# A change to a kernel

A Trainium2 kernel in raw Bass. Each change is traced through the code before it is run; then its result is given, and at the end why.

## The inputs

From the reference program:

~~~python
D_MODEL = 1024
BATCH = 1
SEQ = 512
DEPTH = 2
RET_WIDTH = D_MODEL // 2
RET_HEAD_DIM = 64
RET_HEADS = RET_WIDTH // RET_HEAD_DIM
DIFF_WIDTH = D_MODEL - RET_WIDTH
DIFF_HEAD_DIM = 64
DIFF_V_DIM = 2 * DIFF_HEAD_DIM
DIFF_HEADS = DIFF_WIDTH // DIFF_V_DIM
MIX_WIDTH = RET_WIDTH + DIFF_WIDTH
D_IN_PROJ = 4 * RET_WIDTH + 3 * DIFF_WIDTH
D_FF = -(-8 * D_MODEL // (3 * 256)) * 256
CHUNK = 128
Q_BLOCK = 128
EPS = 1e-6
CTX_LEN = 256
GRID_W = 64
N_MIXERS = 3
HEAD_DIM = 64
N_HEADS = D_MODEL // HEAD_DIM
N_KV_HEADS = max(1, N_HEADS // 4)
NA_WIN_H = 8
NA_WIN_W = 16
NA_QCOLS = 16
NA_KCOLS = NA_QCOLS + NA_WIN_W
SWA_RADIUS = 128
ROPE_THETA = 10000.0
D_FF_2 = ((8 * D_MODEL // 3 + 127) // 128) * 128
CONV_W = 3
RMS_EPS = 1e-6
NEG_INF = -1e30
N_LAYERS_NA = (DEPTH + N_MIXERS - 1) // N_MIXERS
N_LAYERS_SWA = (DEPTH + N_MIXERS - 2) // N_MIXERS
N_LAYERS_GA = (DEPTH + N_MIXERS - 3) // N_MIXERS
_drawn_inputs = setup_inputs
def setup_inputs(seed=0):
    out = dict(first_inputs(seed))
    for name, value in second_inputs(seed + 1).items():
        if name != "x":
            out[name + "_2"] = value
    return out
def setup_inputs(seed=0):
    import zlib
    import numpy as np
    out = dict(_drawn_inputs(seed))
    spreads = {}
    factors = {'ret_norm_g': 4.442,
     'dq_norm_g': 4.166,
     'dk_norm_g': 4.032,
     'lambda_q1': 2.861,
     'diff_norm_g': 3.921,
     'ffn_norm_g': 2.939,
     'ctx_2': 3.268,
     'b_mod_2': 3.475,
     'g_attn_2': 8.0,
     'g_ffn_2': 8.0,
     'na_g_q_2': 8.0,
     'na_g_k_2': 8.0,
     'na_rpb_2': 8.0,
     'swa_g_q_2': 8.0,
     'swa_g_k_2': 21.518,
     'swa_sink_2': 8.0,
     'ffn_conv_b_2': 8.0}
    for name, (base, spread) in spreads.items():
        noise = np.random.default_rng([zlib.crc32(name.encode()), seed]).standard_normal(out[name].shape)
        drawn = base * np.exp(spread * noise) if base else spread * noise
        out[name] = jnp.asarray(drawn.astype(out[name].dtype))
    for name, factor in factors.items():
        out[name] = (out[name] * factor).astype(out[name].dtype)
    return out
~~~

## The kernel

This version passes the check below. Parts that the changes do not touch are left out, as marked.

~~~python
from contextlib import ExitStack
import concourse.bass as bass
from concourse import mybir
import numpy as np
P = 128
D = 1024
KT = D // P
S = 512
C = 256
T2 = S + C
DEPTH = 2
HD = 64
D_FF = 2816
FT = D_FF // P
FH = FT // 2
# ... lines 16 to 21 left out
CTX_AT = S + 2
# ... lines 23 to 29 left out
def _small(name, width):
    SMALL[name] = (sum(w for _, w in SMALL.values()), width)
# ... lines 32 to 34 left out
    ("sink", 16), ("conv", DEPTH * 2 * FT * 4), ("g2_attn", DEPTH * KT * 2), ("g2_ffn", DEPTH * KT * 2),
    ("b_mod", DEPTH * 48 * 2),
):
    _small(_name, _width)
NSMALL = sum(w for _, w in SMALL.values())
IDENT, MEAN64, MEAN128, MEAN1024, ROT = range(5)
# ... lines 41 to 47 stand in the diff
def lo_part(ph, k):
    tiles = POOL_TILES[ph["kind"]]
    if k in tiles:
        return True, ph["h_pool0"] + tiles.index(k) + 1
    return False, ph["h_dve0"] + [t for t in range(KT) if t not in tiles].index(k) + 1
def schedule():
    phases, count = [], {"unit": 0, "norm": 0, "hn": 0, "glu": 0, "conv": 0, "h": 0, "h_pool": 0, "h_dve": 0}
# ... lines 55 to 65 left out
    def proj(weight, first, units, T, tile0, func="copy"):
# ... lines 67 to 117 left out
    for ph, after in zip(phases, phases[1:]):
# ... lines 119 to 123 left out
    for n, ph in enumerate(phases):
# ... lines 125 to 133 left out
def segments(T, at=S):
    segs = [(0, 0, S, 0)]
    if T == T2:
        segs.append((S, at, C, 1))
    return segs
def _f_y(n):
    return 2 * (n + 1) if n < 4 else 8 + (n - 3)
def build(nc, d, out):
    phases = schedule()
    total_units = phases[-1]["unit0"]
    with ExitStack() as stack:
        def sem(name):
            return stack.enter_context(nc.semaphore(name))
# ... lines 147 to 156 left out
        def sb(name, shape, dt=F32):
            t = at(top[0], shape, dt, name)
            top[0] += nbytes(shape)
            return t
# ... lines 161 to 175 left out
        w_raw = [sb(f"w_raw{i}", [P, UNIT]) for i in range(2)]
        w_hi = [sb(f"w_hi{i}", [P, UNIT], F32R) for i in range(2)]
        w_lo = [sb(f"w_lo{i}", [P, UNIT], F32R) for i in range(2)]
        small = sb("small", [P, NSMALL])
        mats = sb("mats", [P, 5, P])
        mod = sb("mod", [P, DEPTH, 6, KT, 2])
        gs = sb("gs", [P, DEPTH, 2, KT, 2])
        mod_sum = sb("mod_sum", [P, 2])
        zero1 = sb("zero1", [P, 1])
        eps1 = sb("eps1", [P, 1])
# ... lines 186 to 191 stand in the diff
        top[0] += wide_size
        temp_at = top[0]
        temp_size = 4 * nbytes([P, 4 + ACTW])
        top[0] += temp_size
        assert top[0] <= nc.sbuf_usable_end, (top[0], nc.sbuf_usable_end)
        wide = Area(wide_at, wide_size)
        proj = wide("proj", [P, 24, T2])
        proj1 = at(wide_at, [P, 28, S], F32, "proj1")
        wide = Area(wide_at, wide_size)
        a_hi = wide("a_hi", [P, FH, ACTW], F32R)
        a_lo = wide("a_lo", [P, FH, ACTW], F32R)
        wide = Area(wide_at, wide_size)
# ... lines 204 to 210 stand in the diff
        wide = Area(wide_at + nbytes([P, 28, S]), wide_size - nbytes([P, 28, S]))
        mod_w = wide("mod_w", [P, D])
        mod_junk = wide("mod_junk", [P, D])
        silu_c = wide("silu_c", [P, 2, D])
        temp = Area(temp_at, temp_size)
        u_pad = [temp(f"u_pad{i}", [P, 4 + ACTW]) for i in range(2)]
        conv_y = [temp(f"conv_y{i}", [P, ACTW]) for i in range(2)]
        temp = Area(temp_at, temp_size)
        n_sq = [temp(f"n_sq{i}", [P, T2]) for i in range(2)]
# ... lines 220 to 226 stand in the diff
        f_r = [temp(f"f_r{i}", [P, S]) for i in range(2)]
        temp = Area(temp_at, temp_size)
        r_dpos, r_dneg = temp("r_dpos", [P, STRIP]), temp("r_dneg", [P, STRIP])
        temp = Area(temp_at, temp_size)
        glu_g = temp("glu_g", [P, S])
        glu_a = temp("glu_a", [P, S])
# ... lines 233 to 257 left out
        s_band = area("s_band", [P, 9 * P])
        s_nsink = area("s_nsink", [P, 16])
        wide = Area(wide_at + nbytes([P, 12, T2]), wide_size - nbytes([P, 12, T2]))
        s_cos, s_sin = wide("s_cos", [P, S]), wide("s_sin", [P, S])
        s_t1, s_t2 = ([wide(f"s_t{n}{i}", [P, S]) for i in range(2)] for n in (1, 2))
# ... lines 263 to 268 stand in the diff
        ready = sem("ready")
        w_loaded = [sem(f"w_loaded{i}") for i in range(2)]
        w_hi_ready = sem("w_hi_ready")
        w_lo_ready = sem("w_lo_ready")
        mm_done = sem("mm_done")
        acc_free = sem("acc_free")
        mod_loaded, mod_step, mod_kept = sem("mod_loaded"), sem("mod_step"), sem("mod_kept")
# ... lines 276 to 288 stand in the diff
        f_sq_ready, f_sum, f_std, f_recip = sem("f_sq_ready"), sem("f_sum"), sem("f_std"), sem("f_recip")
        f_y_ready = sem("f_y_ready")
        tab = {k: sem("tab_" + k) for k in ("retention", "diff", "na", "swa", "rope")}
        sems = {}
        for k, stage in (("r", "retention"), ("d", "diff"), ("n", "neighbour")):
            sems[k] = {n: sem(f"{stage}_{n}") for n in (
                "staged_act", "staged_dve", "v_turned", "v_kept", "scored", "biased", "negmax",
                "exped", "recip", "probs", "turned", "kept", "summed", "evacuated", "bias", "mask_arg")}
        s_scored, s_biased, s_exped, s_recip = sem("s_scored"), sem("s_biased"), sem("s_exped"), sem("s_recip")
        s_probs, s_turned, s_kept, s_values = sem("s_probs"), sem("s_turned"), sem("s_kept"), sem("s_values")
        s_taken, s_v_turned, s_v_kept, s_sunk = sem("s_taken"), sem("s_v_turned"), sem("s_v_kept"), sem("s_sunk")
        rope_mm, rope_a, rope_b, rope_out = sem("rope_mm"), sem("rope_a"), sem("rope_b"), sem("rope_out")
        rpb_loaded, ctx_in = sem("rpb_loaded"), sem("ctx_in")
        stored = sem("stored")
        block = stack.enter_context(nc.Block())
        def begin(eng, names, others=()):
# ... lines 305 to 316 left out
        def pairs(eng, ph, body, peel=False):
            begin_, end = ph.get("pairs", (0, ph["units"] // 2))
            if begin_ == 0 and (ph["unit0"] == 0 or peel):
                body(0, ph["unit0"] == 0)
                begin_ = 1
            if end - begin_ == 1:
                body(begin_, False)
            elif end > begin_:
                with eng.Fori(begin_, end) as i:
                    body(i, False)
# ... lines 327 to 332 left out
        def mat(i):
            return mats[:, i, :]
        N_INPUTS = 16 * 2
        @block.sync
        def _(sp):
            sp.wait_ge(x_in[2], 16)
            def weights(ph):
                u0 = ph["unit0"]
                def body(i, first):
# ... lines 342 to 354 left out
            for ph in ahead(phases):
                if ph["kind"] == "proj" and ph["func"] == "silu":
                    sp.wait_ge(hn_out, ph["hn0"])
                    sp.dma_start(r_dpos[:], d["dist"][0]).then_inc(tab["retention"], 16)
                    sp.dma_start(r_dneg[:], d["dist"][1]).then_inc(tab["retention"], 16)
                if ph.get("weight") == "swa_qkv" and ph["first"] == 8:
                    sp.wait_ge(n_xn_ready, KT * ph["norm0"])
# ... lines 362 to 387 left out
        def _(pool):
            def split(ph):
                u0, cols = ph["unit0"], ph["K"] * P
                def body(i, first):
# ... lines 392 to 396 left out
            def na_bias(ph):
                q = sems["n"]
                pool.wait_ge(tab["na"], 16)
                def tables(j, first):
                    pool.wait_ge(rpb_loaded, j * 16 + 16)
                    for hd in range(2):
                        if not first:
                            pool.wait_ge(q["biased"], BEGUN + j * 12 + (6 * hd + 4 - 12))
                        for kind, off in enumerate((16, 8, 0)):
                            strip = n_rpb[:, hd, :].rearrange("p (r u) -> p r u", u=48)
                            pool.tensor_tensor(
# ... lines 408 to 410 left out
                                ALU.add).then_inc(q["bias"], 1)
# ... lines 412 to 414 left out
            def rope(ph):
                pool.wait_ge(tab["rope"], 32)
                for n in range(ROPE_TILES):
                    pool.wait_ge(hn_out, ph["hn0"] - ROPE_TILES + n + 1)
                    if n >= 2:
                        pool.wait_ge(rope_out, n - 1)
                    pool.tensor_tensor(s_t2[n % 2][:], proj[:, n, 0:S], s_cos[:], ALU.mult).then_inc(rope_b, 1)
            def lo_tiles(ph, source, T):
                for k in POOL_TILES[ph["kind"]]:
                    pool.wait_ge(h_hi_ready, 8 * ph["h0"] + k + 1)
# ... lines 425 to 432 left out
                    lo_tiles(ph, lambda k: n_xn[k % 4][:, 0:ph["T"]], ph["T"])
# ... lines 434 to 436 left out
                    lo_tiles(ph, lambda k: proj[:, k, 0:ph["T"]], ph["T"])
# ... lines 438 to 440 left out
        def _(pe):
            def tile_ready(ph, k):
                if ph["K"] == FH:
                    pe.wait_ge(a_lo_ready, BEGUN + ph["glu0"] + ph["conv0"] - FH + k + 1)
                elif ph["fresh"]:
                    wait_lo(pe, ph["fresh"], k)
            def unit(ph, i, par, first, beside=None):
                u0, K = ph["unit0"], ph["K"]
                hidden = ph["K"] == FH
                hi, lo = (h_hi, h_lo) if not hidden else (b_hi, b_lo) if u0 < MOD_UNITS else (a_hi, a_lo)
                segs = segments(ph["T"], CTX_AT if hidden else S)
                pe.wait_ge(w_lo_ready, i * 2 + (u0 + par + 1))
                if not first:
                    pe.wait_ge(acc_free, i * 2 + (u0 + par - 1))
                for k in range(K):
                    if isinstance(i, int) and i + par == 0:
                        tile_ready(ph, k)
                    for w, r, begin, end in ((w_hi, hi, k == 0, False), (w_hi, lo, False, False),
                                             (w_lo, hi, False, k == K - 1)):
                        for to, frm, n, _ in segs:
                            last = pe.matmul(acc[par][:, to:to + n], w[par][:, k * P:k * P + P],
                                             r[:, k, frm:frm + n], start=begin, stop=end)
                    if k == K - 1:
                        last.then_inc(mm_done, 1)
                    if beside is not None:
                        beside(K * par + k)
            def rotate(ph, n):
                pe.wait_ge(hn_out, ph["hn0"] - ROPE_TILES + n + 1)
# ... lines 469 to 510 stand in the diff
                    for k in range(KT):
                        pe.wait_ge(n_sq_ready, k + 1)
                        add_up(n_sq[k % 2], k == 0, k == KT - 1).then_inc(n_sum, 1)
                else:
                    pe.wait_ge(n_added, KT * n0)
# ... lines 516 to 521 stand in the diff
                pe.wait_ge(acc_free, ph["unit0"])
                with pe.Fori(0, 4) as j:
                    pe.wait_ge(q["staged_act"], j * 1 + (5 * l + 1))
                    pe.wait_ge(q["staged_dve"], j * 2 + (10 * l + 2))
                    def turn_v():
                        for t in range(4):
                            last = pe.transpose(bank(0)[:, t * P:t * P + P], r_v[:, t * P:t * P + P], mat(IDENT))
# ... lines 529 to 627 left out
            def na(ph):
                q = sems["n"]
                with pe.Fori(0, 8) as j:
# ... lines 631 to 667 left out
                    def values(t):
# ... lines 669 to 672 left out
                        if b < 4:
                            o = bank(2 + 4 * hd)[:, b * P:b * P + P]
                            tiles = [KEY_COL[b] // 8, KEY_COL[b] // 8 + 2, 7, 8]
                        else:
                            o = bank(3 + 4 * hd)[:, (b - 4) * P:(b - 3) * P]
                            tiles = [7, 8]
# ... lines 679 to 692 left out
            def swa(ph):
# ... lines 694 to 720 left out
                def turn(s):
# ... lines 722 to 726 left out
                    for hd in range(2):
                        for c in range(5 if 0 < s % 4 < 3 else 4):
                            at_ = (5 * hd + c) * P
                            last = pe.transpose(ps[:, at_:at_ + P], s_s[s % 3][:, hd, c * P:c * P + P], mat(IDENT))
                    last.then_inc(s_turned, 1)
                def values(s):
# ... lines 733 to 736 left out
                    tiles = list(range(max(b - 1, 0), min(b + 2, 4))) + [4, 5]
# ... lines 738 to 754 left out
            for ph in phases:
# ... lines 756 to 764 left out
                elif kind == "retention":
                    pe.wait_ge(hn_out, ph["hn0"])
# ... lines 767 to 771 left out
                elif kind == "na":
                    pe.wait_ge(hn_out, ph["hn0"])
# ... lines 774 to 777 left out
        def _(act):
            begin(act, ("kept",))
            for q in range(4):
                act.dma_start(xT[:, 2 * q:2 * q + 2, 0:S], d["x"][:, 2 * q:2 * q + 2, :]).then_inc(x_in[q], 16)
                if q == 0:
                    act.dma_start(mats[:], d["mats"]).then_inc(constants_in, 16)
# ... lines 784 to 786 left out
            def row(ap):
                return ap.rearrange("p (a n) -> p a n", a=1)
            def hi_part(par, loads, K):
                act.wait_ge(w_loaded[par], loads)
                act.activation(w_hi[par][:, 0:K * P], w_raw[par][:, 0:K * P], ACT.Copy).then_inc(w_hi_ready, 1)
# ... lines 792 to 798 left out
            def units_of(ph, body, peel=0):
# ... lines 800 to 802 left out
                def pair(i, K):
                    def split(par):
                        if K is not None:
                            hi_part(par, i * 16 + (8 * u0 + 32), K)
                    body(i, split)
# ... lines 808 to 815 left out
            def resid(ph):
                T, n0 = ph["norm_T"], ph["norm0"]
                if T == T2:
                    act.wait_ge(ctx_in, 16)
                def body(i, split):
                    for par in range(2):
                        act.wait_ge(mm_done, i * 2 + (ph["unit0"] + par + 1))
                        split(par)
                        if T is not None:
                            act.wait_ge(acc_free, i * 2 + (ph["unit0"] + par + 1))
                            if not (isinstance(i, int) and i == 0):
                                act.wait_ge(n_added, i * 2 + (KT * (n0 - 1) + par))
# ... lines 828 to 830 left out
            def norm(ph):
                n0, T = ph["norm0"], ph["T"]
                if n0 == 0:
                    for k in range(KT):
                        act.wait_ge(x_in[k // 2], 16)
                        if k >= 2:
                            act.wait_ge(n_sum, k - 1)
                        act.activation(n_sq[k % 2][:, 0:T], xT[:, k, 0:T], ACT.Square).then_inc(n_sq_ready, 1)
                    for par in range(2):
                        hi_part(par, 16, KT)
                else:
                    act.activation(stats[:, 20:21], eps1[:], ACT.Sqrt).then_inc(table_in, 1)
# ... lines 843 to 849 stand in the diff
                        act.activation(h_hi[:, k, 0:T], n_xn[k % 4][:, 0:T], ACT.Copy).then_inc(h_hi_ready, 1)
                        continue
                    for to, _, w, c in segments(T):
                        shift = mod[:, ph["layer"], 0 if ph["which"] == "attn" else 3, k, c:c + 1]
                        last = act.activation(h_hi[:, k, to:to + w], n_xn[k % 4][:, to:to + w], ACT.Identity,
                                              bias=shift)
                    last.then_inc(h_hi_ready, 1)
            def take_out(ph):
                def body(i, split):
                    for par in range(2):
                        act.wait_ge(mm_done, i * 2 + (ph["unit0"] + par + 1))
                        dst = proj1 if ph["T"] == S and ph["weight"] == "w_in" else proj
                        if ph["weight"] == "na_qkv":
                            act.activation(by_columns(proj[:, bass.ds(i * 2 + (ph["tile0"] + par), 1), 0:S]),
                                           from_rows(acc[par][:, 0:S]), ACT.Copy)
                            act.activation(proj[:, bass.ds(i * 2 + (ph["tile0"] + par), 1), S:T2],
                                           row(acc[par][:, S:T2]), ACT.Copy).then_inc(acc_free, 1)
# ... lines 867 to 872 left out
                units_of(ph, body)
            def head_norm(ph):
                T, h0 = ph["T"], ph["hn0"]
                dst = proj1 if ph["weight"] == "w_in" else proj
                def square(i, par):
                    act.wait_ge(acc_free, i * 2 + (ph["unit0"] + par + 1))
                    act.activation(row(hn_sq[par][:, 0:T]), dst[:, bass.ds(i * 2 + (ph["tile0"] + par), 1), 0:T],
# ... lines 880 to 890 stand in the diff
                        split(par)
                        square(i, par)
                        if par:
                            root(i, 0)
                        elif not (isinstance(i, int) and i == 0):
                            root(i - 1, 1)
                units_of(ph, body, peel=1 if h0 else 2)
                root(ph["units"] // 2 - 1, 1)
            def glu(ph):
                act.wait_ge(acc_free, ph["unit0"])
                def body(f, split):
# ... lines 902 to 907 left out
                    act.activation(b_hi[:, dyn(f), :], row(glu_a[:]), ACT.Copy).then_inc(glu_hi, 1)
                units_of(ph, body)
            def conv(ph):
                n0, T = ph["conv0"], ph["T"]
                W = ACTW if T == T2 else S
                act.wait_ge(acc_free, ph["unit0"])
                def body(f, split):
                    for par in range(2):
                        act.wait_ge(mm_done, f * 2 + (ph["unit0"] + par + 1))
                        split(par)
                        act.wait_ge(conv_step, BEGUN + f * 7 + 7 * n0)
# ... lines 919 to 921 left out
                    act.wait_ge(conv_step, BEGUN + f * 7 + (7 * n0 + 6))
                    act.activation(conv_y[1][:, 0:W], conv_y[1][:, 0:W], ACT.Silu).then_inc(conv_gate, 1)
                    act.wait_ge(conv_step, BEGUN + f * 7 + (7 * n0 + 7))
                    act.activation(a_hi[:, dyn(f), 0:W], row(conv_y[0][:, 0:W]), ACT.Copy).then_inc(conv_hi, 1)
                units_of(ph, body)
            def retention(ph):
                q, l = sems["r"], ph["layer"]
                def stage(j, scored):
                    act.wait_ge(q["scored"], scored)
                    act.activation(row(r_q[:]), proj1[:, bass.ds(j + 8, 1), :], ACT.Copy).then_inc(q["staged_act"], 1)
                def mask(j, hd):
                    act.wait_ge(q["mask_arg"], BEGUN + j * 4 + (20 * l + 2 * hd + 2))
                    act.activation(r_mask[hd][:], r_mask[hd][:], ACT.Exp).then_inc(q["bias"], 1)
# ... lines 935 to 937 left out
                with act.Fori(0, 4) as j:
                    act.wait_ge(q["v_turned"], BEGUN + j + (4 * l + 1))
                    act.wait_ge(q["summed"], BEGUN + j * 8 + 32 * l)
                    act.activation(r_vs[:].rearrange("p t n -> p (t n)"), bank(0), ACT.Copy).then_inc(q["v_kept"], 1)
# ... lines 942 to 944 left out
            def diff(ph):
# ... lines 946 to 961 left out
                def stage(j, scored):
                    act.wait_ge(q["scored"], scored)
                    act.activation(row(d_q[:]), proj1[:, dyn(j), :], ACT.Copy).then_inc(q["staged_act"], 1)
                def head(j, first):
                    act.wait_ge(q["biased"], BEGUN + j * 8 + 32 * l)
                    act.activation(d_bias[:], d_dist[:], ACT.Copy, scale=dcol("slope", j)).then_inc(q["bias"], 1)
# ... lines 968 to 998 left out
            def fin1(ph):
# ... lines 1000 to 1002 left out
                def square(n):
# ... lines 1004 to 1028 left out
            def na(ph):
# ... lines 1030 to 1034 left out
                with act.Fori(0, 8) as j:
# ... lines 1036 to 1043 left out
                    def exp(t):
                        w = S if t % 6 < 4 else C
                        act.wait_ge(q["negmax"], j * 12 + (t + 1))
                        act.activation(n_s[t % 3][:, 0:w], n_s[t % 3][:, 0:w], ACT.Exp,
                                       bias=stats[:, 3 + t % 3:4 + t % 3],
# ... lines 1049 to 1064 left out
            def swa(ph):
# ... lines 1066 to 1073 left out
                def exp(s):
                    w, at_ = width(s) + 1, 6 * (s % 3)
                    for hd in range(2):
                        act.wait_ge(s_biased, 2 * s + hd + 1)
                        act.activation(s_s[s % 3][:, hd, 0:w], s_s[s % 3][:, hd, 0:w], ACT.Exp,
                                       bias=stats[:, at_ + hd:at_ + hd + 1], scale=-1.0,
# ... lines 1080 to 1100 left out
            for ph in phases:
# ... lines 1102 to 1124 left out
                elif kind == "na":
                    act.wait_ge(hn_out, ph["hn0"])
# ... lines 1127 to 1134 left out
        def _(dve):
            def row(ap):
                return ap.rearrange("p (a n) -> p a n", a=1)
            begin(dve, ("biased", "evacuated", "mask_arg", "probs"), (conv_step, a_lo_ready))
            dve.memset(zero1[:], 0.0).then_inc(ready, 1)
            dve.memset(eps1[:], EPS).then_inc(ready, 1)
            dve.memset(lgam[:, DEPTH * 16:], 0.0).then_inc(ready, 1)
            dve.wait_ge(ready, 3)
            def setup():
                dve.wait_ge(loaded, N_INPUTS)
                for l in range(DEPTH):
                    for m in range(2):
# ... lines 1147 to 1149 left out
                        dve.tensor_tensor_reduce(lam_prod[:], lam_vec[:, 4 * l + 2 * m, :], lam_vec[:, 4 * l + 2 * m + 1, :],
                                                 1.0, 0.0, ALU.mult, ALU.add, lam[:, n:n + 1]).then_inc(lam_step, 1)
# ... lines 1152 to 1161 left out
                dve.tensor_scalar(col("g_na", 0, 8), col("g_na", 0, 8), HD ** -0.5, None, ALU.mult).then_inc(lam_step, 1)
                dve.tensor_scalar(col("g_swa", 0, 8), col("g_swa", 0, 8), HD ** -0.5, None, ALU.mult).then_inc(lam_step, 1)
                dve.tensor_scalar(lgam[:], lgam[:], -1.0, None, ALU.mult).then_inc(lam_step, 1)
# ... lines 1165 to 1184 left out
            def modulation_end():
# ... lines 1186 to 1190 left out
                for l in range(DEPTH):
                    for w, name in enumerate(("g2_attn", "g2_ffn")):
                        dve.scalar_tensor_tensor(
                            out=gs[:, l, w].rearrange("p k c -> p (k c)"),
                            in0=mod[:, l, 1 + 3 * w].rearrange("p k c -> p (k c)"), scalar=1.0,
                            in1=col(name, 16 * l, 16), op0=ALU.add, op1=ALU.mult).then_inc(mod_ready, 1)
                dve.wait_ge(mod_ready, 5)
            def norm(ph):
                n0, T, g = ph["norm0"], ph["T"], ph["h0"]
                w_i = 0 if ph["which"] == "attn" else 1
# ... lines 1201 to 1208 stand in the diff
                    if k >= 4:
                        wait_lo(dve, ph, k - 4)
                    for to, _, w, c in segments(T):
                        gain = col("g_" + ph["which"], KT * ph["layer"] + k) if ph["block"] == 1 else \
# ... lines 1213 to 1219 stand in the diff
                        for to, _, w, c in segments(T):
                            last = dve.tensor_scalar(n_xn[k % 4][:, to:to + w], n_xn[k % 4][:, to:to + w],
                                                     shift(k, c), None, ALU.add)
                    last.then_inc(n_xn_ready, 1)
                def lo(k):
                    dve.wait_ge(h_hi_ready, KT * g + k + 1)
                    for to, _, w, c in segments(T):
                        last = dve.scalar_tensor_tensor(
                            out=h_lo[:, k, to:to + w], in0=n_xn[k % 4][:, to:to + w],
# ... lines 1229 to 1240 left out
            def head_norm(ph):
                T, h0 = ph["T"], ph["hn0"]
# ... lines 1243 to 1245 left out
                def take(i, par):
                    dve.wait_ge(mm_done, i * 2 + (ph["unit0"] + par + 1))
                    if ph["weight"] == "na_qkv":
                        dve.tensor_copy(by_columns(dst[:, bass.ds(i * 2 + (ph["tile0"] + par), 1), 0:S]),
                                        from_rows(acc[par][:, 0:S]))
                        dve.tensor_copy(dst[:, bass.ds(i * 2 + (ph["tile0"] + par), 1), S:T2],
# ... lines 1252 to 1280 stand in the diff
                    dve.wait_ge(ctx_in, 16)
                if T is not None:
                    dve.wait_ge(a_lo_ready, BEGUN + ph["glu0"] + ph["conv0"])
                    dve.memset(n_sum_sq[:, 0:T], 0.0).then_inc(n_added, 1)
                def body(i, first):
                    if ph["unit0"] < MOD_UNITS:
                        modulation(i, ph["unit0"])
                    for par in range(2):
# ... lines 1289 to 1300 left out
                        if T is not None and not (isinstance(i, int) and i + par == 0):
                            before = KT * (n0 - 1) + par
                            dve.wait_ge(n_sq_ready, i * 2 + (KT * n0 + par))
                            dve.wait_ge(n_added, i * 2 + before)
                            dve.tensor_tensor(n_sum_sq[:, 0:T], n_sum_sq[:, 0:T], n_sq[1 - par][:, 0:T], ALU.add
                                              ).then_inc(n_added, 1)
                pairs(dve, ph, body, T is not None)
            def glu(ph):
                n0 = ph["glu0"]
                with dve.Fori(0, FH) as f:
# ... lines 1311 to 1313 left out
                    dve.wait_ge(a_lo_ready, BEGUN + f + n0)
                    dve.tensor_tensor(glu_a[:], acc[1][:, 0:S], glu_g[:], ALU.mult).then_inc(acc_free, 1)
                    dve.wait_ge(glu_hi, f + (n0 + 1))
                    dve.tensor_tensor(b_lo[:, bass.ds(f, 1), :], row(glu_a[:]),
                                      b_hi[:, bass.ds(f, 1), :].bitcast(F32), ALU.subtract).then_inc(a_lo_ready, 1)
            def conv(ph):
                n0, T, l = ph["conv0"], ph["T"], ph["layer"]
# ... lines 1321 to 1324 left out
                with dve.Fori(0, FH) as f:
# ... lines 1326 to 1328 left out
                    for par in range(2):
                        for j in range(3):
                            y, u = conv_y[par][:, 0:W], u_pad[par][:, 1 + j:1 + j + W]
                            if j == 0:
                                dve.wait_ge(a_lo_ready, BEGUN + f + (ph["glu0"] + n0))
                                dve.wait_ge(acc_free, f * 2 + (ph["unit0"] + par + 1))
                                dve.wait_ge(conv_zero, 6 * (n0 // FH + 1))
                                dve.tensor_scalar(y, u, tap(par, 0), tap(par, 3), ALU.mult, ALU.add
                                                  ).then_inc(conv_step, 1)
                            else:
                                dve.wait_ge(conv_step, BEGUN + f * 7 + (m + 3 * par + j))
                                dve.scalar_tensor_tensor(out=y, in0=u, scalar=tap(par, j), in1=y,
                                                         op0=ALU.mult, op1=ALU.add).then_inc(conv_step, 1)
                    dve.wait_ge(conv_gate, f + (n0 + 1))
# ... lines 1343 to 1345 left out
                    dve.wait_ge(conv_hi, f + (n0 + 1))
# ... lines 1347 to 1396 left out
            def diff(ph):
# ... lines 1398 to 1401 left out
                def bias(j, b):
# ... lines 1403 to 1498 left out
                    dve.tensor_tensor(h_lo[:, n, 0:ph["T"]], proj[:, n, 0:ph["T"]],
                                      h_hi[:, n, 0:ph["T"]].bitcast(F32), ALU.subtract).then_inc(h_dve, 1)
            def na(ph):
# ... lines 1502 to 1507 left out
                def pair(j, first):
                    dve.wait_ge(q["scored"], BEGUN + j * 12)
                    dve.tensor_copy(row(n_k[:]), proj[:, bass.ds(j + 8, 1), :]).then_inc(q["staged_dve"], 1)
                    dve.wait_ge(q["v_turned"], BEGUN + j)
                    dve.tensor_copy(row(n_v[:]), proj[:, bass.ds(j + 16, 1), :]).then_inc(q["staged_dve"], 1)
                    def bias(t):
                        hd, b = divmod(t, 6)
                        w = S if b < 4 else C
                        table = n_bias[:, hd, MASK_KIND[b], :] if b < 4 else n_bias[:, 0, 0, 2 * P:4 * P]
                        dve.wait_ge(q["bias"], j * 6 + (3 * hd + 3))
                        dve.wait_ge(q["scored"], BEGUN + j * 12 + (t + 1))
                        if t >= 3:
                            dve.wait_ge(q["turned"], BEGUN + j * 12 + (t - 2))
                        else:
                            dve.wait_ge(q["turned"], BEGUN + j * 12)
                        dve.memset(pace[:, 2:3], 0.0)
                        dve.tensor_tensor_reduce(n_s[t % 3][:, 0:w], bank(4 + t % 2, w), table, 1.0, NEG,
                                                 ALU.add, ALU.max, stats[:, t % 3:t % 3 + 1]).then_inc(q["biased"], 1)
                        dve.wait_ge(q["biased"], BEGUN + j * 12 + (t + 1))
                        dve.tensor_scalar(stats[:, 3 + t % 3:4 + t % 3], stats[:, t % 3:t % 3 + 1], -1.0, None,
                                          ALU.mult).then_inc(q["negmax"], 1)
                    def probs(t):
                        w = S if t % 6 < 4 else C
                        dve.wait_ge(q["exped"], j * 12 + (t + 1))
                        dve.reciprocal(stats[:, 9 + t % 3:10 + t % 3], stats[:, 6 + t % 3:7 + t % 3]
                                       ).then_inc(q["recip"], 1)
                        dve.wait_ge(q["recip"], j * 12 + (t + 1))
                        dve.tensor_scalar(n_s[t % 3][:, 0:w], n_s[t % 3][:, 0:w], stats[:, 9 + t % 3:10 + t % 3],
                                          None, ALU.mult).then_inc(q["probs"], 1)
                    for t in range(13):
                        if t == 2 and not first:
                            evacuate(j - 1, 1)
                        if t == 9:
                            evacuate(j, 0)
                        if t < 12:
                            bias(t)
                        if t >= 1:
                            probs(t - 1)
# ... lines 1546 to 1569 left out
            def swa(ph):
# ... lines 1571 to 1575 left out
                def bias(s):
# ... lines 1577 to 1584 left out
                    for hd in range(2):
                        at_ = 6 * (s % 3) + hd
# ... lines 1587 to 1589 left out
                def probs(s):
                    w, at_ = width(s), 6 * (s % 3)
# ... lines 1592 to 1645 left out
def constants():
# ... lines 1647 to 1650 left out
    mats = np.zeros((P, 5, P), np.float32)
# ... lines 1652 to 1665 left out
        first = np.clip(c - 8, 0, GRID - 16)
# ... lines 1667 to 1670 left out
    before = np.where(k >= p, 0.0, NEG)
    after = np.where(k <= p, 0.0, NEG)
# ... lines 1673 to 1682 left out
def lay_out(i):
    def units(w):
        L, K, N = w.shape
# ... lines 1686 to 1740 left out
    for n, (_, width) in SMALL.items():
# ... lines 1742 to 1756 left out
    got = r.results[0]["out_dram"]
    return np.ascontiguousarray(got.transpose(2, 1, 0)).reshape(1, S, D)
~~~

## The check

Each version is built for the chip and then run in the instruction-level simulator with its race detector on. The run must end, and the outputs must be finite and agree with the reference within bounds. A version can fail by a data race, a semaphore race, a deadlock, NaN or inf, wrong values, a read of memory that it has not written, or a refusal by the build. The simulator fills memory that was never written with NaN and refuses most reads of bytes that still belong to an earlier tile. The race detector takes semaphore waits and drains, with what follows from them, as order. Queue order serves between TensorE's matmuls and transposes, except in the row-tile case below; on another engine it does not order a compute instruction's write after an earlier compute instruction's read, whatever the distance. It also counts as data races, when nothing orders them, two engines on one PSUM bank and 32-partition quadrant, reads included; two matmuls from different row tiles of one tiling mode into one bank and quadrant; and two Pool instructions in which different Q7 cores both read or both write the same 16 partitions, the cores being counted from each operand's start partition. A wait on an engine's compute instruction covers its earlier compute instructions. Most reads of SBUF or PSUM bytes last written under another tensor's name are refused, padding included.

## Change 1, to the kernel above

~~~diff
--- before.py
+++ after.py
@@ -41,7 +41,7 @@
 MOD_UNITS = 2 * DEPTH * 48
 BEGUN = 1
 ROPE_TILES = 10
-ROPE_AT = {3: 0, 4: 1, 9: 2, 10: 3, 12: 4, 13: 5, 15: 6}
+ROPE_AT = {6: 0, 7: 1, 9: 2, 10: 3, 12: 4, 13: 5, 15: 6}
 KEY_COL = [0, 8, 24, 32]
 MASK_KIND = [0, 1, 1, 2]
 POOL_TILES = {"norm": (2, 4, 6), "fin1": (0, 1, 2, 4, 6), "fin2": (0, 2, 4, 6)}
@@ -186,6 +186,8 @@
         lgam = sb("lgam", [P, DEPTH * 16 + 2])
         lam = sb("lam", [P, 16])
         stats = sb("stats", [P, 24])
+        n_rs = sb("n_rs", [P, T2 // P])
+        hn_rs = [sb(f"hn_rs{i}", [P, T2 // P, 2]) for i in range(2)]
         pace = sb("pace", [P, 4])
         wide_at = top[0]
         wide_size = nbytes([P, 24, T2])
@@ -204,7 +206,6 @@
         b_hi = wide("b_hi", [P, FH, S], F32R)
         b_lo = wide("b_lo", [P, FH, S], F32R)
         wide = Area(wide_at, wide_size)
-        n_rstd = wide("n_rstd", [P, T2])
         n_xn = [wide(f"n_xn{i}", [P, T2]) for i in range(4)]
         lam_vec = wide("lam_vec", [P, DEPTH * 4, HD])
         lam_prod = wide("lam_prod", [P, HD])
@@ -220,7 +221,6 @@
         n_sum_sq = temp("n_sum_sq", [P, T2])
         temp = Area(temp_at, temp_size)
         hn_sq = [temp(f"hn_sq{i}", [P, T2]) for i in range(2)]
-        hn_r = [temp(f"hn_r{i}", [P, T2]) for i in range(2)]
         temp = Area(temp_at, temp_size)
         d_s_more = [temp(f"d_s{i}", [P, S]) for i in (6, 7)]
         f_sq = [temp(f"f_sq{i}", [P, S]) for i in range(2)]
@@ -263,6 +263,8 @@
         ps = stack.enter_context(nc.psum_tensor("ps", [P, 8 * 512], F32))
         acc = [ps[:, 1024 * i:1024 * i + 1024] for i in range(2)]
         sums = [ps[:, 2048 + 1024 * i:3072 + 1024 * i] for i in range(2)]
+        n_token = sums[1][:, 1000:1000 + T2 // P]
+        hn_token = [sums[i][:, 1008:1008 + 2 * T2 // P] for i in range(2)]
         def bank(i, n=512):
             return ps[:, 512 * i:512 * i + n]
         loaded = sem("loaded")
@@ -276,13 +278,13 @@
         silu_c_ready, mod_ready = sem("silu_c_ready"), sem("mod_ready")
         lam_step, lam_exp = sem("lam_step"), sem("lam_exp")
         n_sq_ready, n_sum, n_std = sem("n_sq_ready"), sem("n_sum"), sem("n_std")
-        n_recip, n_xn_ready, n_scaled, n_added = sem("n_recip"), sem("n_xn_ready"), sem("n_scaled"), sem("n_added")
+        n_recip, n_cast, n_xn_ready, n_scaled, n_added = sem("n_recip"), sem("n_cast"), sem("n_xn_ready"), sem("n_scaled"), sem("n_added")
         h_hi_ready = sem("h_hi_ready")
         h_pool, h_dve = sem("h_pool"), sem("h_dve")
         x_in = [sem(f"x_in{i}") for i in range(4)]
         constants_in, table_in = sem("constants_in"), sem("table_in")
         hn_sq_ready, hn_sum, hn_std = sem("hn_sq_ready"), sem("hn_sum"), sem("hn_std")
-        hn_recip, hn_out = sem("hn_recip"), sem("hn_out")
+        hn_recip, hn_cast, hn_out = sem("hn_recip"), sem("hn_cast"), sem("hn_out")
         a_lo_ready = sem("a_lo_ready")
         conv_step, conv_gate, conv_hi = sem("conv_step"), sem("conv_gate"), sem("conv_hi")
         conv_zero, glu_hi = sem("conv_zero"), sem("glu_hi")
@@ -469,42 +471,67 @@
                 if n >= 2:
                     pe.wait_ge(rope_a, n - 1)
                 else:
-                    pe.wait_ge(hn_std, ph["hn0"])
+                    pe.wait_ge(hn_out, ph["hn0"])
                 pe.matmul(bank(6 + n % 2), mat(ROT), proj[:, n, 0:S], start=True, stop=True).then_inc(rope_mm, 1)
             def units_beside_rotations(ph):
+                tail = ends[0]
+                ends[0] = None
                 def beside(at_):
+                    tail(at_)
                     if at_ in ROPE_AT:
                         rotate(ph, ROPE_AT[at_])
                 for par in range(2):
                     unit(ph, 0, par, False, beside)
             def plain_units(ph):
+                tail = ends[0]
+                ends[0] = None
                 def body(i, first):
                     for par in range(2):
-                        unit(ph, i, par, first)
-                pairs(pe, ph, body, ph["fresh"] is not None or ph["K"] == FH)
+                        unit(ph, i, par, first, tail if isinstance(i, int) and i + par == 0 else None)
+                pairs(pe, ph, body, ph["fresh"] is not None or ph["K"] == FH or tail is not None)
             def head_sum(ph, n, par):
                 pe.wait_ge(hn_sq_ready, n + (ph["hn0"] + 1))
-                for to, _, w, _ in segments(ph["T"]):
-                    last = pe.matmul(sums[par][:, to:to + w], mat(MEAN64), hn_sq[par][:, to:to + w],
-                                     start=True, stop=True)
+                for t in range(ph["T"] // P):
+                    last = pe.matmul(hn_token[par][:, 2 * t:2 * t + 2], hn_sq[par][:, t * P:t * P + P],
+                                     mats[:, MEAN64, 0:P:HD], start=True, stop=True)
                 last.then_inc(hn_sum, 1)
+            def head_cast(ph, n, par):
+                pe.wait_ge(hn_recip, n + (ph["hn0"] + 1))
+                if not isinstance(n, int):
+                    pe.wait_ge(hn_out, n + (ph["hn0"] - 1))
+                elif n + ph["hn0"] >= 2:
+                    pe.wait_ge(hn_out, n + ph["hn0"] - 1)
+                for t in range(ph["T"] // P):
+                    last = pe.matmul(sums[par][:, t * P:t * P + P],
+                                     hn_rs[par][:, t, :].rearrange("p (h e) -> p h e", e=1).broadcast_to([P, 2, HD]),
+                                     mat(IDENT), start=True, stop=True)
+                last.then_inc(hn_cast, 1)
+            ends = [None]
             def normed_units(ph):
-                first = ph["unit0"] == 0
-                unit(ph, 0, 0, first)
+                first, n = ph["unit0"] == 0, ph["units"]
+                unit(ph, 0, 0, first, ends[0])
                 unit(ph, 0, 1, first)
                 head_sum(ph, 0, 0)
-                if ph["units"] > 2:
-                    with pe.Fori(1, ph["units"] // 2) as i:
+                if n > 2:
+                    with pe.Fori(1, n // 2) as i:
                         unit(ph, i, 0, False)
                         head_sum(ph, i * 2 - 1, 1)
+                        head_cast(ph, i * 2 - 2, 0)
                         unit(ph, i, 1, False)
                         head_sum(ph, i * 2, 0)
-                head_sum(ph, ph["units"] - 1, 1)
+                        head_cast(ph, i * 2 - 1, 1)
+                def tail(k):
+                    if k == 2:
+                        head_sum(ph, n - 1, 1)
+                        head_cast(ph, n - 2, 0)
+                    if k == 5:
+                        head_cast(ph, n - 1, 1)
+                ends[0] = tail
             def norm(ph):
-                n0, segs = ph["norm0"], segments(ph["T"])
+                n0, tiles = ph["norm0"], range(ph["T"] // P)
                 def add_up(square, begin, end):
-                    for to, _, w, _ in segs:
-                        last = pe.matmul(sums[0][:, to:to + w], mat(MEAN1024), square[:, to:to + w],
+                    for t in tiles:
+                        last = pe.matmul(n_token[:, t:t + 1], square[:, t * P:t * P + P], mats[:, MEAN1024, 0:1],
                                          start=begin, stop=end)
                     return last
                 if n0 == 0:
@@ -516,6 +543,11 @@
                     add_up(n_sum_sq, True, False)
                     pe.wait_ge(n_sq_ready, KT * n0 + KT)
                     add_up(n_sq[1], False, True).then_inc(n_sum, 1)
+                pe.wait_ge(n_recip, n0 + 1)
+                for t in tiles:
+                    last = pe.matmul(sums[0][:, t * P:t * P + P], n_rs[:, t:t + 1].broadcast_to([P, P]), mat(IDENT),
+                                     start=True, stop=True)
+                last.then_inc(n_cast, 1)
             def retention(ph):
                 q = sems["r"]
                 l = ph["layer"]
@@ -843,7 +875,7 @@
                     act.wait_ge(table_in, n0)
                     act.wait_ge(mm_done, ph["unit0"])
                 act.wait_ge(n_sum, 8 + n0)
-                act.activation(n_rstd[:, 0:T], sums[0][:, 0:T], ACT.Sqrt, bias=eps1[:]).then_inc(n_std, 1)
+                act.activation(n_rs[:, 0:T // P], n_token[:, 0:T // P], ACT.Sqrt, bias=eps1[:]).then_inc(n_std, 1)
                 for k in range(KT):
                     act.wait_ge(n_xn_ready, KT * n0 + k + 1)
                     if ph["block"] == 1 or k in POOL_TILES["norm"]:
@@ -880,11 +912,8 @@
                                    ACT.Square).then_inc(hn_sq_ready, 1)
                 def root(i, par):
                     act.wait_ge(hn_sum, i * 2 + (h0 + par + 1))
-                    if isinstance(i, int):
-                        act.wait_ge(hn_out, max(2 * i + h0 + par - 1, h0))
-                    else:
-                        act.wait_ge(hn_out, i * 2 + (h0 + par - 1))
-                    act.activation(hn_r[par][:, 0:T], sums[par][:, 0:T], ACT.Sqrt, bias=eps1[:]).then_inc(hn_std, 1)
+                    act.activation(hn_rs[par][:, 0:T // P, :].rearrange("p t h -> p (t h)"),
+                                   hn_token[par][:, 0:2 * T // P], ACT.Sqrt, bias=eps1[:]).then_inc(hn_std, 1)
                 def body(i, split):
                     for par in range(2):
                         act.wait_ge(mm_done, i * 2 + (ph["unit0"] + par + 1))
@@ -1201,8 +1230,8 @@
                 if n0 == 0:
                     dve.wait_ge(constants_in, 32)
                 dve.wait_ge(n_std, n0 + 1)
-                dve.reciprocal(n_rstd[:, 0:T], n_rstd[:, 0:T]).then_inc(n_recip, 1)
-                dve.wait_ge(n_recip, n0 + 1)
+                dve.reciprocal(n_rs[:, 0:T // P], n_rs[:, 0:T // P]).then_inc(n_recip, 1)
+                dve.wait_ge(n_cast, n0 + 1)
                 def shift(k, c):
                     return mod[:, ph["layer"], 3 * w_i, k, c:c + 1]
                 def normed(k):
@@ -1213,7 +1242,7 @@
                             gs[:, ph["layer"], w_i, k, c:c + 1]
                         last = dve.scalar_tensor_tensor(
                             out=n_xn[k % 4][:, to:to + w], in0=xT[:, k, to:to + w], scalar=gain,
-                            in1=n_rstd[:, to:to + w], op0=ALU.mult, op1=ALU.mult)
+                            in1=sums[0][:, to:to + w], op0=ALU.mult, op1=ALU.mult)
                     if ph["block"] == 2 and k in POOL_TILES["norm"]:
                         last.then_inc(n_scaled, 1)
                         dve.wait_ge(n_scaled, 3 * (n0 - 2 * DEPTH) + k // 2)
@@ -1252,29 +1281,36 @@
                                         row(acc[par][:, S:T2])).then_inc(acc_free, 1)
                     else:
                         dve.tensor_copy(tile(i, par), row(acc[par][:, 0:T])).then_inc(acc_free, 1)
+                def invert(i, par):
+                    dve.wait_ge(hn_std, i * 2 + (h0 + par + 1))
+                    r = hn_rs[par][:, 0:T // P, :].rearrange("p t h -> p (t h)")
+                    dve.reciprocal(r, r).then_inc(hn_recip, 1)
                 def scale(i, par):
-                    dve.wait_ge(hn_std, i * 2 + (h0 + par + 1))
-                    dve.reciprocal(hn_r[par][:, 0:T], hn_r[par][:, 0:T]).then_inc(hn_recip, 1)
-                    dve.wait_ge(hn_recip, i * 2 + (h0 + par + 1))
+                    dve.wait_ge(hn_cast, i * 2 + (h0 + par + 1))
                     dve.scalar_tensor_tensor(out=tile(i, par), in0=tile(i, par),
                                              scalar=dcol(ph["gains"][0], i * 2 + (ph["gains"][1] + par)),
-                                             in1=row(hn_r[par][:, 0:T]), op0=ALU.mult, op1=ALU.mult
+                                             in1=row(sums[par][:, 0:T]), op0=ALU.mult, op1=ALU.mult
                                              ).then_inc(hn_out, 1)
                 beside = ph["unit0"] < MOD_UNITS
+                last = ph["units"] // 2 - 1
                 if beside:
                     modulation(0, ph["unit0"])
                 take(0, 0)
                 take(0, 1)
-                scale(0, 0)
-                if ph["units"] > 2:
-                    with dve.Fori(1, ph["units"] // 2) as i:
+                invert(0, 0)
+                if last:
+                    with dve.Fori(1, last + 1) as i:
                         if beside:
                             modulation(i, ph["unit0"])
                         take(i, 0)
+                        invert(i - 1, 1)
+                        scale(i - 1, 0)
+                        take(i, 1)
+                        invert(i, 0)
                         scale(i - 1, 1)
-                        take(i, 1)
-                        scale(i, 0)
-                scale(ph["units"] // 2 - 1, 1)
+                invert(last, 1)
+                scale(last, 0)
+                scale(last, 1)
             def resid(ph):
                 T, n0 = ph["norm_T"], ph["norm0"]
                 if T == T2:
~~~

### Trace

1. Hunks in order.
 - `ROPE_AT`: rotations 0 and 1 move from slots 3 and 4 to 6 and 7.
 - `n_rs` [P,6] and `hn_rs[0..1]` [P,6,2] are added; `n_rstd` (wide) and `hn_r` (temp) go.
 - `n_token` and `hn_token` name columns of `sums` in PSUM.
 - Semaphores `n_cast` and `hn_cast` are added.
 - PE: `rotate` waits on `hn_out`; `tail` is carried in `ends[0]`; `head_sum` writes tokens; `head_cast` is new; the norm sums go to `n_token`, with a broadcast into `sums[0]`.
 - ACT: Sqrt on tokens; the `hn_out` waits in `root` go.
 - DVE: reciprocals on the small tiles; `normed` and `scale` read `sums` in PSUM; `invert` is split out and the loop reordered.

2. PSUM places. `sums[0]` is ps columns 2048:3072 (banks 4, 5) and `sums[1]` is 3072:4096 (banks 6, 7). `n_token` is 4072:4078, bank 7. `hn_token[0]` is 3056:3068, bank 5. `hn_token[1]` is 4080:4092, bank 7. A broadcast with T=512 fills only bank 4 or 6. With T=768 it also fills columns 512:768 of `sums`, in bank 5 or 7, the bank of the same parity's tokens.

3. Operand algebra. `head_sum` has `hn_sq` [128 features, 128 tokens] stationary and MEAN64 columns 0 and 64 moving, so the output is [128 tokens, 2], one mean per head half. `head_cast` has stationary [128 tokens, 2×64 repeated] and the identity moving, so output row m, column n is `hn_rs[n, t, m//64]`. That is the wanted broadcast. DVE takes one PSUM tensor input in `scale` and in `normed`; the other is SBUF, which is legal. Each token column and each `hn_rs` entry up to T//P is written before it is read.

4. Space. `n_rs` is 24 bytes and each `hn_rs` 48 bytes per partition, while two wide tiles leave. Growth is small.

5. Does the tail deadlock? In the next phase's first unit, k=2 runs `head_sum(n-1,1)`, `head_cast(n-2,0)`, and k=5 runs `head_cast(n-1,1)`. ACT's final `root(units//2-1, 1)` waits only on `hn_sum`; DVE's `invert(last,1)` waits on that `hn_std`; then come `scale(last,0)` and `scale(last,1)`. The unit itself needs `acc_free` from takes already done. No cycle appears. `rotate` at slot 6 waits `hn_out` ≥ hn0, after the slot-5 cast; that also covers the DVE reads of banks 6 and 7. Closed.

6. Steady loop for `hn_rs`. `root(i,0)` rewrites `hn_rs[0]`, last read by `head_cast(2i-2,0)`. PE issues that cast before `head_sum(2i,0)`, whose `hn_sum` `root` awaits. Closed. `head_cast(2i,0)` overwrites `sums[0]`; its wait `hn_out` ≥ hn0+2i-1 covers scales through item 2i-2. Closed.

7. What orders `head_sum(2i,0)`, a PE write into bank 5, after `scale` of item 2i-2, a DVE read of `sums[0][:, 0:T]`? Take i=2, so items 2 and 4. PE in trip 2: `unit(2,0)`, `head_sum(3,1)`, `head_cast(2,0)`, `unit(2,1)`, `head_sum(4,0)`.
 - `head_cast(2,0)` waits `hn_out` ≥ hn0+1: item 0 only.
 - `unit(2,1)` waits `acc_free` ≥ u0+4: `take(1,1)`, earlier on DVE.
 - `head_sum(4,0)` waits `hn_sq_ready` ≥ hn0+5: ACT's `square(2,0)`, which waits `acc_free` ≥ u0+5, that is `take(2,0)`.
 - DVE in trip 2: `take(2,0)`, `invert(1,1)`, `scale(1,0)`, `take(2,1)`. `take(2,0)` precedes the scale of item 2, so it does not cover it.
 - `w_lo_ready` for the unit follows from weight splitting on ACT (`hi_part` after `mm_done`) and Pool. Part of Pool's `split` is left out, but weight splitting has no visible tie to `hn_out`.
 So none of the printed waits orders the pair.

8. Is T=768 ever met in a head-normed phase? DVE's `head_norm.take` has `if ph["weight"] == "na_qkv"` and copies `acc[par][:, S:T2]`, so the neighbourhood projection is head-normed over 768 columns. `scale` then reads `row(sums[par][:, 0:T])` into bank 5, all four quadrants, and `head_sum` writes all 128 partitions of bank 5. The columns are disjoint, but the Trainium skill's PSUM page says the hazard is by bank and quadrant, not by address. The removed code kept `hn_r` in SBUF, so DVE did not read this bank there.

9. Other parity: `head_sum(2i+1,1)` writes bank 7 and follows `square(i,1)`, hence `take(i,1)`, while `scale(i-1,1)` comes after `take(i,1)` on DVE. The same gap. ACT's `root(i,0)` also reads bank 5 tokens with no order against `scale(i-1,0)`. In block 1 T is 512, so tokens and broadcasts stay in different banks.

10. Norm sums. `add_up` runs t=0..5 with `start=begin` into six columns of bank 7. The first pass: t=0 clears the bank's bits and sets column 0; t=1 clears the bank again; after the last t only its column has its bit set. In the next pass, with `start=False`, every earlier column finds its bit clear and overwrites. The skill's PSUM page states exactly this for two groups open in one bank. At n0=0 with four tiles, columns 0 to 2 lose k=0. For later norms `add_up(n_sum_sq, True, False)` is lost in all but the last column, leaving one square tile of eight. Finite but wrong values follow. The old code had one segment per bank (512, then 256 in the next), so it was safe.

11. Remaining norm order: `n_cast` follows `n_recip`, and DVE reads `sums[0]` only after `n_cast`. The broadcast's own starts do no harm, since nothing accumulates there. The first `head_sum` comes after units that need all lo tiles, after `normed`. Closed.

12. Weighing. Two faults stand. The lost accumulation is certain but silent until outputs are compared at the end. The unordered PE and DVE accesses to banks 5 and 7 in the 768-column head norms are reported by the race detector during the run, from semaphore order alone, before any comparison. A data race is forecast first, with wrong values as the close alternative.

Verdict before the run: it fails with a data race (chance of passing: 3 in 100).

### Result

The version was refused by the build.

~~~text
AssertionError: matmul: the stationary operand (lhsT) lowers to [[12, 128], [1, 2], [0, 64]], which must be a [K, M] pattern with exactly one free dimension (got 3 dims including the partition dim); slice or rearrange lhsT so its free dims merge (the compiler back end: "RHS AP can only have one free dimension")
  line 442, in build: @block.tensor
  line 792, in _: normed_units(ph)
  line 519, in normed_units: head_cast(ph, i * 2 - 2, 0)
  line 505, in head_cast: last = pe.matmul(sums[par][:, t * P:t * P + P],
~~~

## Trying a fix

The build refuses the stationary operand of `head_cast`. `hn_rs` is [P, 6, 2], so its partition step is 12; `[:, t, :]` leaves `[1, 2]`, and `broadcast_to([P, 2, HD])` adds `[0, 64]`. Those two free dims cannot merge, while a stationary pattern may have only one. Step 3 accepted this new line for its algebra alone. A repair needs one matmul per head half, each with a `[0, 64]` pattern and 64 output partitions. This keeps `hn_rs` small.

Steps 7, 9 and 10 hold too: `head_sum` needs the scale of item n-2 finished, and the bank 7 sums, which accumulate in turns, need one start per bank. Also, at `hn0` 0 the first trip's `hn_out` wait in `head_cast` evaluates to 2 - 2 - 1 = -1. The old ACT code used `peel=1 if h0 else 2`, which likely kept such loop counts positive, so that trip is written out.

~~~diff
--- before.py
+++ after.py
@@ -492,4 +492,8 @@
             def head_sum(ph, n, par):
                 pe.wait_ge(hn_sq_ready, n + (ph["hn0"] + 1))
+                if not isinstance(n, int):
+                    pe.wait_ge(hn_out, n + (ph["hn0"] - 1))
+                elif n + ph["hn0"] >= 2:
+                    pe.wait_ge(hn_out, n + ph["hn0"] - 1)
                 for t in range(ph["T"] // P):
                     last = pe.matmul(hn_token[par][:, 2 * t:2 * t + 2], hn_sq[par][:, t * P:t * P + P],
@@ -498,12 +502,9 @@
             def head_cast(ph, n, par):
                 pe.wait_ge(hn_recip, n + (ph["hn0"] + 1))
-                if not isinstance(n, int):
-                    pe.wait_ge(hn_out, n + (ph["hn0"] - 1))
-                elif n + ph["hn0"] >= 2:
-                    pe.wait_ge(hn_out, n + ph["hn0"] - 1)
                 for t in range(ph["T"] // P):
-                    last = pe.matmul(sums[par][:, t * P:t * P + P],
-                                     hn_rs[par][:, t, :].rearrange("p (h e) -> p h e", e=1).broadcast_to([P, 2, HD]),
-                                     mat(IDENT), start=True, stop=True)
+                    for h in range(2):
+                        last = pe.matmul(sums[par][h * HD:h * HD + HD, t * P:t * P + P],
+                                         hn_rs[par][:, t, h:h + 1].broadcast_to([P, HD]),
+                                         mat(IDENT), start=True, stop=True)
                 last.then_inc(hn_cast, 1)
             ends = [None]
@@ -513,12 +514,17 @@
                 unit(ph, 0, 1, first)
                 head_sum(ph, 0, 0)
-                if n > 2:
-                    with pe.Fori(1, n // 2) as i:
-                        unit(ph, i, 0, False)
-                        head_sum(ph, i * 2 - 1, 1)
-                        head_cast(ph, i * 2 - 2, 0)
-                        unit(ph, i, 1, False)
-                        head_sum(ph, i * 2, 0)
-                        head_cast(ph, i * 2 - 1, 1)
+                def steady(i):
+                    unit(ph, i, 0, False)
+                    head_sum(ph, i * 2 - 1, 1)
+                    head_cast(ph, i * 2 - 2, 0)
+                    unit(ph, i, 1, False)
+                    head_sum(ph, i * 2, 0)
+                    head_cast(ph, i * 2 - 1, 1)
+                looped = 1 if ph["hn0"] else 2
+                if looped == 2 and n > 2:
+                    steady(1)
+                if n // 2 > looped:
+                    with pe.Fori(looped, n // 2) as i:
+                        steady(i)
                 def tail(k):
                     if k == 2:
@@ -533,5 +539,5 @@
                     for t in tiles:
                         last = pe.matmul(n_token[:, t:t + 1], square[:, t * P:t * P + P], mats[:, MEAN1024, 0:1],
-                                         start=begin, stop=end)
+                                         start=begin and t == 0, stop=end)
                     return last
                 if n0 == 0:
~~~

Each cast operand now has one free dim, and its output fills 64 partitions from 0 or 64 within one row tile. The moved wait orders scale n-2, sum n, root n and cast n in banks 5 and 7. The awaited scale needs only sums, casts and units issued earlier, so no cycle appears. One start per bank keeps all token sums. Remaining risks are the column placement at partition 64 and left-out phase order around the deferred tail. Passing is more likely than not. Chance of passing: 66 in 100.

The patched version stopped with an error in the simulator.

~~~text
RuntimeError: I-1967: start=False matmul into ps outside an open accumulation group in that PSUM bank (none started, already stopped, or the data belongs to another group): missing start=True?
~~~

### A second try, on top of the first

The first fault is gone: the split `head_cast` built. The first patch fell short in `add_up`. With `start=begin and t == 0` the written bits would give right sums on the chip, but the message refuses a `start=False` matmul outside an open group in its bank. On the closing call `stop=end` ends bank 7's group at t=0, and t=1 follows with `start=False`. A stricter reading of "the data belongs to another group" would refuse t=1 of the opening call already, because its column was never started; the message does not say which matmul I-1967 is. A repair can supply one group that starts over every token column and stops over all of them after the last addition. A zero product over the full width does both, from `zero1`, which DVE sets before its third `ready`.

~~~diff
--- before.py
+++ after.py
@@ -536,8 +536,16 @@
             def norm(ph):
                 n0, tiles = ph["norm0"], range(ph["T"] // P)
+                def add_zero(begin):
+                    return pe.matmul(n_token[:, 0:ph["T"] // P], zero1[:, 0:1].broadcast_to([P, P]),
+                                     mats[:, IDENT, 0:ph["T"] // P], start=begin, stop=not begin)
                 def add_up(square, begin, end):
+                    if begin:
+                        pe.wait_ge(ready, 3)
+                        add_zero(True)
                     for t in tiles:
                         last = pe.matmul(n_token[:, t:t + 1], square[:, t * P:t * P + P], mats[:, MEAN1024, 0:1],
-                                         start=begin and t == 0, stop=end)
+                                         start=False, stop=False)
+                    if end:
+                        last = add_zero(False)
                     return last
                 if n0 == 0:
~~~

Every token column now belongs to one group, opened and closed over the full width, and nothing else writes bank 7 in between. Adding zero leaves the sums unchanged, and the last matmul still raises `n_sum`. The wait on `ready` orders the reads of `zero1` after its memset. Remaining risks are a race or deadlock in the head norms' left-out surroundings, which the run had likely not reached, and the 64-partition outputs. Passing is somewhat more likely than not. Chance of passing: 66 in 100.

The patched version passed the check.

The run confirms the patched version as a whole for the check; it was not run on a chip. No hunk of the first patch was tested alone, neither the moved `hn_out` wait nor the written-out first trip, whose need was read from `peel=1 if h0 else 2`. Once the wait stands in `head_sum`, the first trip's counts at `hn0` 0 are 0 and 1, so the move alone already removes the -1. The split of `head_cast` cures the build's refusal. "A repair needs one matmul per head half" is too strict: a tile with the repeats written out would also have one free dim. The first patch's sums were already right by the written bits, so the zero products of the second change only what the simulator accepts. Whether a stop on the last tile's matmul alone would have satisfied it was not tried. Where `T` is 512, tokens and broadcasts lie in different banks, and the wait in `head_sum` orders more than the banks ask. "Steps 7, 9 and 10 hold too" is too wide: `take(i, 1)` orders step 9's `root(i, 0)` after `scale(i - 1, 0)`.

## Why change 1 failed

A repeat nested inside a stepped dim stays a second free dim, and the build allows a stationary operand one; that rule comes from the message. Before the change these matmuls used whole matrices such as `mat(MEAN64)`. The simulator adds a second rule, as its message puts it: these `start=False` matmuls need a group still open in their bank. The old norm sums had one segment per bank, each with its own start and stop.

On a chip. The build refuses this version, so no program exists and nothing reaches a chip.

The trace in hindsight. Step 3 went wrong. It took "stationary [128 tokens, 2×64 repeated]", checked the algebra and DVE's PSUM inputs, and never wrote the operand as step and count pairs. The one-free-dim limit itself is stated only by the message.

Step 4 says that two wide tiles leave, but only `n_rstd` was in the wide area; the two `hn_r` tiles were in temp. Both areas have fixed sizes, so their leaving frees nothing for the new tiles; the growth is small all the same.

Step 12 ranked a race first without settling whether the build accepts the kernel.

The bank findings of steps 7 to 9 were never run by themselves. One claim of step 9 is false by the printed code: ACT issues `root(i, 0)` after `square(i, 1)`, which waits on `acc_free` for `take(i, 1)`, and DVE issues `scale(i - 1, 0)` before that take, so the two are ordered. The gap of step 7 holds, and the patched version closes it with the `hn_out` wait at the head of `head_sum`. The lost accumulation of step 10 was not shown as wrong values by any run either. Step 12 called it silent until the outputs are compared, but I-1967 shows that the simulator checks accumulation groups during the run: it stopped the first patch at a `start=False` matmul outside an open group. The patched version gives all token columns one group, opened and closed over the full width.

To carry over. When a matmul's stationary operand is a broadcast or rearranged view, write out its [step, count] pairs and check that everything after the partition dim merges into one; a repeat nested inside a stepped dim does not. When several columns accumulate in turns in one PSUM bank and quadrant, open the group once and close it only after the last matmul of all of them.
